# A change to a kernel

A Trainium2 kernel in Tile. Each change is traced through the code before it is run; then its result is given, and at the end why.

## The inputs

From the reference program:

~~~python
D_MODEL = 1024
BATCH = 1
SEQ = 512
DEPTH = 1
HEAD_DIM = 64
N_FOX_HEADS = 8
N_NSA_HEADS = 8
N_NSA_KV = 2
NSA_GROUP = N_NSA_HEADS // N_NSA_KV
FOX_WIDTH = N_FOX_HEADS * HEAD_DIM
NSA_WIDTH = N_NSA_HEADS * HEAD_DIM
MIX_WIDTH = FOX_WIDTH + NSA_WIDTH
KV_WIDTH = N_NSA_KV * HEAD_DIM
CMP_LEN = 32
CMP_STRIDE = 16
CMP_HIDDEN = 256
SEL_LEN = 64
SEL_TOPK = 16
WINDOW = 512
Q_BLOCK = 128
SEL_Q_BLOCK = 64
D_FF = 4 * D_MODEL
ROPE_THETA = 10000.0
EPS = 1e-6
NEG = -1e30
FORCE_BONUS = 1e4
IN_SIZES = [FOX_WIDTH, FOX_WIDTH, FOX_WIDTH, N_FOX_HEADS,
            NSA_WIDTH,
            KV_WIDTH, KV_WIDTH,
            KV_WIDTH, KV_WIDTH,
            KV_WIDTH, KV_WIDTH,
            3 * N_NSA_HEADS]
N_IN = sum(IN_SIZES)
kernel_name = "hymba_fox_nsa_hybrid_layer"
_drawn_inputs = setup_inputs
def setup_inputs(seed: int = 0) -> dict:
    key = jax.random.key(seed)
    ks = jax.random.split(key, 24)
    nrm = lambda k, shape, fan: jax.random.normal(k, shape, jnp.float32) * (fan ** -0.5)
    gain = lambda k, shape: 1.0 + 0.02 * jax.random.normal(k, shape, jnp.float32)
    small = lambda k, shape: 0.01 * jax.random.normal(k, shape, jnp.float32)
    L = DEPTH
    return {
        "x": jax.random.normal(ks[0], (BATCH, SEQ, D_MODEL), jnp.float32),
        "g_attn": gain(ks[1], (L, D_MODEL)),
        "w_in": nrm(ks[2], (L, D_MODEL, N_IN), D_MODEL),
        "b_f": jax.random.uniform(ks[3], (L, N_FOX_HEADS), jnp.float32, 1.0, 5.0),
        "b_gate": small(ks[4], (L, 3 * N_NSA_HEADS)),
        "cmpk_pe": 0.1 * jax.random.normal(ks[5], (L, CMP_LEN, HEAD_DIM), jnp.float32),
        "cmpk_w1": nrm(ks[6], (L, CMP_LEN * HEAD_DIM, CMP_HIDDEN), CMP_LEN * HEAD_DIM),
        "cmpk_b1": small(ks[7], (L, CMP_HIDDEN)),
        "cmpk_w2": nrm(ks[8], (L, CMP_HIDDEN, HEAD_DIM), CMP_HIDDEN),
        "cmpk_b2": small(ks[9], (L, HEAD_DIM)),
        "cmpv_pe": 0.1 * jax.random.normal(ks[10], (L, CMP_LEN, HEAD_DIM), jnp.float32),
        "cmpv_w1": nrm(ks[11], (L, CMP_LEN * HEAD_DIM, CMP_HIDDEN), CMP_LEN * HEAD_DIM),
        "cmpv_b1": small(ks[12], (L, CMP_HIDDEN)),
        "cmpv_w2": nrm(ks[13], (L, CMP_HIDDEN, HEAD_DIM), CMP_HIDDEN),
        "cmpv_b2": small(ks[14], (L, HEAD_DIM)),
        "g_fox": gain(ks[15], (L, FOX_WIDTH)),
        "g_nsa": gain(ks[16], (L, NSA_WIDTH)),
        "w_out": nrm(ks[17], (L, MIX_WIDTH, D_MODEL), MIX_WIDTH),
        "g_mlp": gain(ks[18], (L, D_MODEL)),
        "w_up": nrm(ks[19], (L, D_MODEL, D_FF), D_MODEL),
        "w_down": nrm(ks[20], (L, D_FF, D_MODEL), D_FF),
        "g_final": gain(ks[21], (D_MODEL,)),
    }
def setup_inputs(seed=0):
    import zlib
    import numpy as np
    out = dict(_drawn_inputs(seed))
    spreads = {}
    factors = {'b_gate': 22.968,
     'cmpk_pe': 4.236,
     'cmpk_b1': 29.959,
     'cmpk_b2': 22.641,
     'cmpv_b1': 7.964,
     'cmpv_b2': 4.281,
     'g_fox': 70.728,
     'g_nsa': 72.661,
     'g_mlp': 14.045,
     'g_final': 21.904}
    for name, (base, spread) in spreads.items():
        noise = np.random.default_rng([zlib.crc32(name.encode()), seed]).standard_normal(out[name].shape)
        drawn = base * np.exp(spread * noise) if base else spread * noise
        out[name] = __import__('jax').numpy.asarray(drawn.astype(out[name].dtype))
    for name, factor in factors.items():
        out[name] = (out[name] * factor).astype(out[name].dtype)
    return out
~~~

## The kernel

This version passes the check below. Parts that the changes do not touch are left out, as marked.

~~~python
import math
from collections import deque
from contextlib import ExitStack
import numpy as np
import concourse.bass as bass
import concourse.tile as tile
from concourse import mybir
F32 = mybir.dt.float32
F32R = mybir.dt.float32r
AF = mybir.ActivationFunctionType
ALU = mybir.AluOpType
P = 128
D = 1024
S = 512
NT = 4
NK = 8
DH = 64
NSTK = 20
NWARM = 10
ON_POOL = {5, 8, 11, 14, 17} | set(range(22, 34))
BIG = 1e30
EPS = 1e-6
GELU_C = math.sqrt(2.0 / math.pi)
C_GA, C_GM, C_GF, C_GN, C_BFG, C_PEK, C_PEV, C_SEL = 0, 8, 16, 20, 24, 25, 41, 57
C_ID = 72
C_MASK = C_ID + 128
C_MC = C_MASK + 512
C_CQ = C_MC + 128
C_CK = C_CQ + 512
C_CC = C_CK + 512
C_B1 = C_CC + 128
C_B2 = C_B1 + 512
C_W2 = C_B2 + 128
C_END = C_W2 + 256
def hybrid_layer(tc, x, xT, wp, wfg, cst, gfin, out):
    nc = tc.nc
    uid = [0]
    def nm(s):
        uid[0] += 1
        return f"{s}_{uid[0]}"
    def f32(ap):
        return ap.bitcast(F32)
    stacks = {}
    def open_pool(name, side, **kw):
        stacks[name] = ExitStack()
        return stacks[name].enter_context(tc.tile_pool(name=name, bufs=1, side=side, reuse_waits="tile", **kw))
    def close_pool(*names):
        for n in names:
            stacks.pop(n).close()
    order = tc.manual_schedule(engines={mybir.EngineType.PE})
    order.__enter__()
    nc.scalar.preload_act_table_set("natural_log_exp_and_others")
# ... lines 53 to 59 left out
    psp = psum.enter_context(tc.tile_pool(name="psp", bufs=1, space=bass.MemoryType.PSUM))
    n_banks = {"S": 2, "T": 2, "O": 2, "acc": 2}
    def stk(n, dt=F32R):
        return pp.tile([P, S], dt, tag="stk", name=nm(n), bufs=NSTK)
    def big(n, dt=F32R):
        return xp.tile([P, 8, S], dt, tag="big", name=nm(n), bufs=2)
    def t6(n, shape, dt=F32):
        return atp.tile(shape, dt, tag="t6", name=nm(n), bufs=4)
    def t8(n, dt=F32R):
        return atp.tile([P, 4, S], dt, tag="t8", name=nm(n), bufs=2)
    def w2k(n, dt=F32):
        return atp.tile([P, S], dt, tag="w2", name=nm(n), bufs=4)
    def bank(tag):
        return psp.tile([P, 512], F32, tag=tag, name=nm(tag), bufs=n_banks[tag])
    def sub(eng, o, a, b):
        eng.tensor_tensor(o, a, b, op=ALU.subtract)
    next_piece = [0]
    class Ring:
        def __init__(self, pool, nh, nr):
            self.pool, self.nh, self.nr, self.queue = pool, nh, nr, deque()
        def load(self, parts=1, before=None):
            i = next_piece[0]
            next_piece[0] += 1
            raw = self.pool.tile([P, 1024], F32, tag="wr", name=nm("wr"), bufs=self.nr)
            hi = self.pool.tile([P, 1024], F32R, tag="wh", name=nm("wh"), bufs=self.nh)
            lo = self.pool.tile([P, 1024], F32R, tag="wl", name=nm("wl"), bufs=self.nh)
            for k in range(parts):
                if before is not None:
                    before(k)
                c = slice(k * 1024 // parts, (k + 1) * 1024 // parts)
                nc.sync.dma_start(raw[:, c], wp[i, :, c])
                nc.scalar.activation(hi[:, c], raw[:, c], AF.Copy)
                sub(nc.gpsimd if i in ON_POOL else nc.vector, lo[:, c], raw[:, c], f32(hi[:, c]))
            return hi, lo
        def piece(self):
            if not self.queue:
                self.ahead()
            return self.queue.popleft()
        def ahead(self, n=1):
            for _ in range(n):
                self.queue.append(self.load())
    ring = Ring(rp, 3, 2)
    def mm3(ps, lh, ll, rh, rl, first, last):
        nc.tensor.matmul(ps, lh, rh, start=first, stop=False)
        nc.tensor.matmul(ps, ll, rh, start=False, stop=False)
        nc.tensor.matmul(ps, lh, rl, start=False, stop=last)
    def rsqrt(ss, scale, n, rname):
        v = cp.tile([P, n], F32, tag=f"rv{n}", name=nm("rv"), bufs=2)
        r = cp.tile([P, n], F32, tag=rname, name=nm(rname))
        t = cp.tile([P, n], F32, tag=f"rt{n}", name=nm("rt"), bufs=2)
        nc.vector.tensor_scalar(v, ss, scale, EPS, op0=ALU.mult, op1=ALU.add)
        nc.scalar.activation(t, v, AF.Ln)
        nc.scalar.activation(r, t, AF.Exp, scale=-0.5)
        nc.vector.tensor_mul(t, r, r)
        nc.vector.tensor_mul(t, t, v)
        nc.vector.tensor_scalar(t, t, -0.5, 1.5, op0=ALU.mult, op1=ALU.add)
        nc.vector.tensor_mul(r, r, t)
        return r
    warm = w2k("warm")[:, 0:P]
    nc.gpsimd.memset(warm, 0.0)
    ps = bank("acc")
    for _ in range(NWARM):
        nc.tensor.matmul(ps[:, 0:P], warm, warm, start=True, stop=True)
    c1 = cp.tile([P, C_ID], F32, name="c1")
# ... lines 124 to 127 left out
    pek, pev = c1[:, C_PEK:C_PEK + 16], c1[:, C_PEV:C_PEV + 16]
    xh, xl = big("xh"), big("xl")
    def load_x(k0, n):
        raw = t6("xr", [P, 2, S])
        nc.sync.dma_start(raw[:, 0:n, :], xT[:, k0:k0 + n, :])
        for k in range(n):
            kt = k0 + k
            nc.scalar.activation(xh[:, kt, :], raw[:, k, :], AF.Copy, scale=ga[:, kt:kt + 1])
            nc.vector.scalar_tensor_tensor(xl[:, kt, :], raw[:, k, :], ga[:, kt:kt + 1], f32(xh[:, kt, :]),
                                           op0=ALU.mult, op1=ALU.subtract)
    def natural_group(tags, first=False, between=None):
        banks = [bank(t) for t in tags]
        for m in range(4):
            if first and m == 0:
                wh, wl = ring.load(parts=2, before=lambda k: load_x(k, 1))
            else:
                if first:
                    load_x(2 * m, 2)
                wh, wl = ring.piece()
            if not first:
                ring.ahead()
            for k in range(2):
                kt = 2 * m + k
                for tb in range(NT):
                    tok = slice(tb * P, tb * P + P)
                    cols = slice(k * 512, k * 512 + 512)
                    mm3(banks[tb], xh[:, kt, tok], xl[:, kt, tok], wh[:, cols], wl[:, cols], kt == 0, kt == 7)
            if between is not None:
                between(m)
        return banks
    def trans_unit(ps, wh, wl, m, kts=range(NK)):
        for kt in kts:
            cols = slice(kt * m, kt * m + m)
            mm3(ps, wh[:, cols], wl[:, cols], xh[:, kt, :], xl[:, kt, :], kt == 0, kt == 7)
    q_banks = natural_group(["S", "S", "O", "O"], first=True)
    c2 = cp.tile([P, C_CQ - C_ID], F32, name="c2")
# ... lines 164 to 169 left out
    ssx = cp.tile([P, NT], F32, name="ssx")
    for tb in range(NT):
# ... lines 172 to 175 left out
    rb = xp.tile([P, S], F32, name="rb")
# ... lines 177 to 181 left out
    def rope(outt, ps, tab, tb, nh, dup=False):
# ... lines 183 to 193 left out
        nc.gpsimd.tensor_tensor(outt, t1, t2, op=ALU.add)
    def q_stack(A, B, src, eng=None):
        nc.scalar.activation(A[0:64, :], src[0:64, :], AF.Copy)
        nc.scalar.activation(B[64:128, :], src[64:128, :], AF.Copy)
        sub(eng or nc.vector, A[64:128, :], src[0:64, :], f32(A[0:64, :]))
        sub(eng or nc.vector, B[0:64, :], src[64:128, :], f32(B[64:128, :]))
    qn = t8("qn", F32).rearrange("p t (h d) -> p t h d", d=64)
    for tb in range(NT):
        rope(qn[:, tb], q_banks[tb], cq, tb, 8)
    QS = [stk("qs") for h in range(8)]
    def norm_row():
        ps = bank("T")
        for tb in range(NT):
            nc.tensor.transpose(ps[:, tb * P:tb * P + P], r1[:, tb:tb + 1].to_broadcast([P, P]), ident)
        nc.scalar.activation(rb, ps, AF.Copy)
    c3 = t6("c3", [P, C_END - C_CC])
    nc.sync.dma_start(c3, cst[:, C_CC:C_END])
    def cc(a, n):
        return c3[:, a - C_CC:a - C_CC + n]
    raw = rp.tile([P, 1024], F32, tag="wr", name=nm("wr"), bufs=2)[:, 0:256].rearrange("p (k c) -> p k c", k=NK)
# ... lines 214 to 217 left out
    XX = []
# ... lines 219 to 221 left out
        ps = bank(("acc", "T")[i])
# ... lines 223 to 233 left out
    def q_trans(m):
        for pr in (2 * m, 2 * m + 1):
            ps = bank("T")
            for tb in range(NT):
                nc.tensor.transpose(ps[:, tb * P:tb * P + P], qn[:, tb, 2 * pr:2 * pr + 2, :].rearrange("p h d -> p (h d)"), ident)
            q_stack(QS[2 * pr], QS[2 * pr + 1], ps)
    psfg = bank("acc")
    for kt in range(NK):
# ... lines 242 to 249 left out
    nc.scalar.activation(zl, zfg, AF.Exp, scale=-1.0)
    gt = cp.tile([P, NT, 24], F32, name="gt")
    def gate_trans():
        pg = bank("S")
        for tb in range(NT):
            nc.tensor.transpose(pg[:, tb * 32:tb * 32 + 32], zl[:, tb * P:tb * P + P], ident[0:32, 0:32])
        pgv = pg[:, 0:128].rearrange("p (t j) -> p t j", t=NT)
        nc.vector.tensor_scalar(gt, pgv[:, :, 8:32], 1e38, 1.0, op0=ALU.min, op1=ALU.add)
        nc.vector.reciprocal(gt, gt)
    cs = cp.tile([64, S], F32R, name="cs")
    az = w2k("az")[0:8, :]
    ones = cp.tile([8, 1], F32, name="ones")
# ... lines 262 to 264 left out
    nc.scalar.activation(az, az, AF.Exp, scale=-1.0)
    nc.scalar.activation(az, az, AF.Ln, bias=1.0)
    nc.vector.scalar_tensor_tensor(az, zf, 0.0, az, op0=ALU.min, op1=ALU.subtract)
    cf = w2k("cf")[0:64, :]
    nc.gpsimd.memset(cf, 0.0)
    nc.vector.tensor_tensor_scan(out=cf[0:8, :], data0=ones.to_broadcast([8, S]), data1=az, initial=0.0, op0=ALU.mult, op1=ALU.add)
    nc.scalar.activation(cs, cf, AF.Copy)
    nc.vector.tensor_sub(cs[32:40, :], cf[0:8, :], f32(cs[0:8, :]))
    hbu = stk("hbu", F32)
    hb, hu = hbu[:, 0:256], hbu[:, 256:512]
    def cmp_in(which):
# ... lines 276 to 278 left out
        t = XX[which]
        nc.gpsimd.memset(xf[:, :, :, 31:32], 0.0)
        for g in range(2):
            src = bass.AP(tensor=t.tensor, offset=t[:, g, 0:1].offset, ap=[list(t.ap[0]), [1, 16], [8, 31]])
            nc.vector.tensor_tensor(xf[:, :, g, 0:31], src, pe.unsqueeze(2).to_broadcast([P, 16, 31]), op=ALU.add)
        xv = xf.rearrange("p l g n -> p l (g n)")
        nc.scalar.activation(ch[:, :, 0:64], xv, AF.Copy)
        sub(nc.vector, ch[:, :, 64:128], xv, f32(ch[:, :, 0:64]))
        return ch
    CH = [cmp_in(0)]
    cbank = {}
    def cmp_first(m):
        which = m // 2
        if m % 2 == 0:
            cbank[which] = bank("acc")
        ps = cbank[which][:, 0:256]
        for a in range(2):
            wh, wl = ring.piece()
            ring.ahead()
            for k in range(4):
                kt = 8 * (m % 2) + 4 * a + k
# ... lines 300 to 302 left out
        if m % 2 == 1:
            hs = hb[64 * which:64 * which + 64, :]
            t = w2k("hl")[0:64, 0:256]
            nc.scalar.activation(t, ps[64:128, :], AF.Copy)
            nc.vector.tensor_tensor(t, ps[0:64, :], t, op=ALU.add)
            nc.vector.tensor_tensor(hs, t, cc(C_B1 + 256 * which, 256)[0:64, :], op=ALU.add)
    def with_kv(m):
        if m < 2:
            q_trans(m)
        if m == 1:
            CH.append(cmp_in(1))
        cmp_first(m)
    kv_banks = natural_group(["S", "S", "O", "O"], between=with_kv)
    kn = t8("kn", F32).rearrange("p t (h a d) -> p t h a d", a=2, d=64)
    VN = pp.tile([P, NT, 4, P], F32R, name="VN")
    for tb in range(NT):
        rope(kn[:, tb], kv_banks[tb], ck, tb, 4, dup=True)
        v = kv_banks[tb][:, 256:512].rearrange("p (h d) -> p h d", d=64)
        nc.scalar.activation(VN[:, tb, :, 0:64], v, AF.Copy, scale=r1[:, tb:tb + 1])
        nc.vector.scalar_tensor_tensor(VN[:, tb, :, 64:128], v, r1[:, tb:tb + 1], f32(VN[:, tb, :, 0:64]),
                                       op0=ALU.mult, op1=ALU.subtract)
    nc.vector.tensor_mul(hu, hb, hb)
    nc.vector.scalar_tensor_tensor(hu, hu, 1.0 / 0.044715, hb, op0=ALU.add, op1=ALU.mult)
    nc.scalar.activation(hu, hu, AF.Exp, scale=-2.0 * GELU_C * 0.044715)
    nc.vector.tensor_scalar(hu, hu, 1e38, 1.0, op0=ALU.min, op1=ALU.add)
    nc.vector.reciprocal(hu, hu)
    nc.vector.tensor_mul(hb, hb, hu)
    w2hl = stk("w2hl").rearrange("p (a k d) -> p a k d", a=2, k=4)
    w2h, w2l = w2hl[:, 0], w2hl[:, 1]
    w2v = cc(C_W2, 256).rearrange("p (k d) -> p k d", k=4)
    nc.scalar.activation(w2h, w2v, AF.Copy)
    sub(nc.gpsimd, w2l, w2v, f32(w2h))
    KC = pp.tile([P, 2, 64], F32R, name="KC")
    VC = pp.tile([P, 2, P], F32R, name="VC")
    hh = pp.tile([P, 2, 64], F32R, name="hh")
    hl = pp.tile([P, 2, 64], F32R, name="hl")
    vhh, vhl = [stk(n).rearrange("p (k g h n) -> p k g h n", k=2, g=2, h=4) for n in ("vhh", "vhl")]
    cmps = {}
    def cmp_hidden():
        pt = bank("S")
        for k in range(2):
            nc.tensor.transpose(pt[:, P * k:P * k + P], hb[:, P * k:P * k + P], ident)
        ptv = pt[:, 0:256].rearrange("p (k w j) -> p k w j", k=2, w=2)
        nc.scalar.activation(hh, ptv[:, :, 0, :], AF.Copy)
        nc.vector.tensor_sub(hl, ptv[:, :, 0, :], f32(hh))
        for k in range(2):
            v = ptv[:, k, 1, :].rearrange("p (g n) -> p g n", g=2).unsqueeze(2).to_broadcast([P, 2, 4, 32])
            nc.scalar.activation(vhh[:, k], v, AF.Copy)
            nc.vector.tensor_sub(vhl[:, k], v, f32(vhh[:, k]))
    def cmp_second():
        pk = bank("S")
        for k in range(2):
            mm3(pk[0:64, 0:64], hh[:, k, :], hl[:, k, :], w2h[:, k, :], w2l[:, k, :], k == 0, k == 1)
        for g in range(2):
            for k in range(2):
                mm3(pk[:, 64 + 64 * g:128 + 64 * g], vhh[:, k, g].rearrange("p h n -> p (h n)"),
                    vhl[:, k, g].rearrange("p h n -> p (h n)"), w2h[:, 2 + k, :], w2l[:, 2 + k, :], k == 0, k == 1)
        kt_ = w2k("kcn")
        kc, kr, k2 = [kt_[0:64, 64 * i:64 * i + 64] for i in range(3)]
        kd = kt_[0:64, 256:384].rearrange("p (a d) -> p a d", a=2)
        vf = kt_[:, 384:512].rearrange("p (g d) -> p g d", g=2)
        nc.vector.tensor_tensor(kc, pk[0:64, 0:64], cc(C_B2, 64)[0:64, :], op=ALU.add)
        nc.vector.tensor_tensor(vf, pk[:, 64:192].rearrange("p (g d) -> p g d", g=2),
                                cc(C_B2 + 64, 64).unsqueeze(1).to_broadcast([P, 2, 64]), op=ALU.add)
        tab = cc(C_CC, 128)[0:64, :]
        nc.vector.tensor_mul(kr, kc, tab[:, 0:64])
        nc.vector.tensor_mul(k2[:, 0:32], kc[:, 32:64], tab[:, 64:96])
        nc.vector.tensor_mul(k2[:, 32:64], kc[:, 0:32], tab[:, 96:128])
        nc.vector.tensor_tensor(kd, kr.unsqueeze(1).to_broadcast([64, 2, 64]), k2.unsqueeze(1).to_broadcast([64, 2, 64]), op=ALU.add)
        nc.scalar.activation(VC[:, :, 0:64], vf, AF.Copy)
        nc.vector.tensor_sub(VC[:, :, 64:128], vf, f32(VC[:, :, 0:64]))
        cmps["kd"] = kd
    def cmp_keys():
        pt2 = bank("S")
        nc.tensor.transpose(pt2[:, 0:64], cmps["kd"].rearrange("p a d -> p (a d)"), ident[0:64, 0:64])
        pv = pt2[:, 0:64].rearrange("p (g n) -> p g n", g=2)
        nc.scalar.activation(KC[:, :, 0:32], pv, AF.Copy)
        nc.vector.tensor_sub(KC[:, :, 32:64], pv, f32(KC[:, :, 0:32]))
    KH = [stk("kh") for i in range(4)]
    KL = [stk("kl") for i in range(4)]
    def k_trans(i):
        ps = bank("S")
        for tb in range(NT):
            nc.tensor.transpose(ps[:, tb * P:tb * P + P], kn[:, tb, i].rearrange("p a d -> p (a d)"), ident)
        nc.scalar.activation(KH[i], ps, AF.Copy)
        nc.vector.tensor_sub(KL[i], ps, f32(KH[i]))
    def with_vf(m):
        if m == 1:
            gate_trans()
            cmp_hidden()
        if m == 2:
            cmp_second()
            k_trans(0)
            k_trans(1)
        if m == 3:
            cmp_keys()
            k_trans(2)
            k_trans(3)
    VF = fvp.tile([P, NT, 8, P], F32R, name="VF")
    vf_banks = natural_group(["T", "T", "acc", "acc"], between=with_vf)
    for tb in (3, 0, 1, 2):
        v = vf_banks[tb].rearrange("p (h d) -> p h d", d=64)
        nc.scalar.activation(VF[:, tb, :, 0:64], v, AF.Copy, scale=r1[:, tb:tb + 1])
        nc.vector.scalar_tensor_tensor(VF[:, tb, :, 64:128], v, r1[:, tb:tb + 1], f32(VF[:, tb, :, 0:64]),
                                       op0=ALU.mult, op1=ALU.subtract)
    def cmp_scores(g):
        pc = []
        for qq in range(2):
            ps = bank("S")
            for a in range(2):
                qb = 2 * qq + a
                for h in range(4):
                    c = (a * 4 + h) * 64
                    nc.tensor.matmul(ps[:, c:c + 64], QS[4 * g + h][:, qb * P:qb * P + P], KC[:, g, :],
                                     start=True, stop=True)
            pv = ps.rearrange("p (a h j n) -> p a h j n", a=2, h=4, j=2)
            s = w2k("cs")[:, 0:256].rearrange("p (a h n) -> p a h n", a=2, h=4)
            for a in range(2):
                nc.vector.tensor_tensor(s[:, a], pv[:, a, :, 0, :], mc[:, 2 * qq + a, :].unsqueeze(1).to_broadcast([P, 4, 32]), op=ALU.add)
                nc.vector.tensor_tensor(s[:, a], pv[:, a, :, 1, :], s[:, a], op=ALU.add)
            m = cp.tile([P, 8], F32, tag="cm", name=nm("cm"), bufs=2)
            sv = s.rearrange("p a h n -> p (a h) n")
            nc.vector.tensor_reduce(m, sv, axis=mybir.AxisListType.X, op=ALU.min)
            nc.vector.tensor_scalar(m, m, 1e20, None, op0=ALU.min)
            nc.vector.tensor_tensor(sv, sv, m.unsqueeze(2).to_broadcast([P, 8, 32]), op=ALU.subtract)
            nc.scalar.activation(s, s, AF.Exp, scale=-1.0)
            pc.append((s, sv, m))
        return pc
    def cmp_norm(g, pc):
        for qq, (s, sv, m) in enumerate(pc):
            nc.vector.tensor_reduce(m, sv, axis=mybir.AxisListType.X, op=ALU.add)
            nc.vector.tensor_scalar(m, m, 0.5, None, op0=ALU.max)
            nc.vector.reciprocal(m, m)
            gv = gt[:, 2 * qq:2 * qq + 2, 12 * g:12 * g + 12].rearrange("p a (h c) -> p a h c", c=3)[:, :, :, 0]
            mv = m.rearrange("p (a h) -> p a h", a=2)
            nc.vector.tensor_tensor(mv, mv, gv, op=ALU.mult)
            nc.vector.tensor_tensor(sv, sv, m.unsqueeze(2).to_broadcast([P, 8, 32]), op=ALU.mult)
    def cmp_trans(pc):
        pt = bank("T")
        for qb in range(NT):
            nc.tensor.transpose(pt[:, qb * P:qb * P + P], pc[qb // 2][0][:, qb % 2].rearrange("p h n -> p (h n)"), ident)
        ch = stk("pch")
        cl = stk("pcl")
        nc.scalar.activation(ch, pt, AF.Copy)
        nc.vector.tensor_sub(cl, pt, f32(ch))
        return ch, cl
    cmp_p, cmp_t, o_bank = {}, {}, {}
    class Job:
        def __init__(self, q, kh, kl, v, bias, gate):
            self.q, self.q2, self.kh, self.kl, self.v, self.bias, self.gate = q, q, kh, kl, v, bias, gate
        def score(self, i):
            w = P * (i + 1)
            if i == 0:
                self.ps, self.p, self.st = [], [], []
            if i != 1:
                self.sb = bank("S")
            ps = self.sb[:, P:P + w] if i == 1 else self.sb[:, 0:w]
            qs = slice(i * P, i * P + P)
            nc.tensor.matmul(ps, self.q[:, qs], self.kh[:, 0:w], start=True, stop=False)
            nc.tensor.matmul(ps, self.q2[:, qs], self.kl[:, 0:w], start=False, stop=True)
            self.ps.append(ps)
        def soft(self, i):
            self.p.append(atp.tile([P, P * (i + 1)], F32, tag=f"sp{i}", name=nm("sp"), bufs=2))
            self.st.append(atp.tile([P, 3], F32, tag="st", name=nm("st"), bufs=16))
            m, den = self.st[i][:, 0:1], self.st[i][:, 1:2]
            nc.vector.tensor_tensor_reduce(out=self.p[i], in0=self.ps[i], in1=self.bias(i), scale=1.0, scalar=1e35,
                                           op0=ALU.add, op1=ALU.min, accum_out=m)
            nc.scalar.activation(self.p[i], self.p[i], AF.Exp, bias=m, scale=-1.0, accum_out=den)
        def norm(self, i):
            den, rs = self.st[i][:, 1:2], self.st[i][:, 2:3]
            nc.vector.reciprocal(rs, den)
            g = 1.0 if self.gate is None else self.gate(i)
            nc.gpsimd.tensor_scalar(self.p[i], self.p[i], rs, g, op0=ALU.mult, op1=ALU.mult)
        def trans(self, i):
            if i == 0:
                self.th = t6("pth", [P, 13 * P], F32R)
                self.tl = t6("ptl", [P, 13 * P], F32R)
                self.pt = []
            n = i + 1
            if i != 1:
                self.tb = bank("T")
            pt = self.tb[:, P:3 * P] if i == 1 else self.tb[:, 0:P * n]
            for j in range(n):
                nc.tensor.transpose(pt[:, j * P:j * P + P], self.p[i][:, j * P:j * P + P], ident)
            self.pt.append(pt.rearrange("p (n c) -> p n c", n=n))
        def blocks(self, t, i):
            if i == 0:
                return t[:, 0:P].unsqueeze(1)
            return bass.AP(tensor=t.tensor, offset=t[:, i * P:i * P + 1].offset,
                           ap=[list(t.ap[0]), [3 * P, i + 1], [1, P]])
        def hi(self, i):
            nc.scalar.activation(self.blocks(self.th, i), self.pt[i], AF.Copy)
        def lo(self, i):
            sub(nc.vector, self.blocks(self.tl, i), self.pt[i], self.blocks(f32(self.th[:, :]), i))
        def pv(self, o, part, first, last):
            t = (self.th, self.tl)[part]
            for j in range(NT):
                nc.tensor.matmul(o[:, j * P:S], self.v(j), t[:, 4 * j * P:(3 * j + NT) * P],
                                 start=first and part == 0 and j == 0, stop=last and part == 1 and j == NT - 1)
    class Out:
        def __init__(self, y, g):
            self.y, self.g, self.acc = y, g, None
        def copy(self, h, o):
            self.t = w2k("ot")[0:64, :]
            nc.scalar.activation(self.t, o[64:128, :], AF.Copy)
        def add(self, h, o):
            if h % 2 == 0:
                self.o = w2k("oo")
            r = slice(64 * (h % 2), 64 * (h % 2) + 64)
            nc.vector.tensor_tensor(self.o[r, :], o[0:64, :], self.t, op=ALU.add)
        def pair(self, h):
            pr = h // 2
            g = self.g[:, pr:pr + 1]
            nc.scalar.activation(self.y[0][:, pr, :], self.o, AF.Copy, scale=g)
            t = w2k("sq")
            nc.scalar.activation(t, self.o, AF.Square)
            nc.vector.scalar_tensor_tensor(self.y[1][:, pr, :], self.o, g, f32(self.y[0][:, pr, :]),
                                           op0=ALU.mult, op1=ALU.subtract)
            if self.acc is not None:
                (nc.vector if pr == 3 else nc.gpsimd).tensor_tensor(t, t, self.acc, op=ALU.add)
            self.acc = t
        def head(self, h, o):
            self.copy(h, o)
            self.add(h, o)
            if h % 2 == 1:
                self.pair(h)
        def r(self, rname):
            ps = bank("T")
            for tb in range(NT):
                nc.tensor.matmul(ps[:, 2 * tb:2 * tb + 2], self.acc[:, tb * P:tb * P + P], onesc, start=True, stop=True)
            return rsqrt(ps[:, 0:8].rearrange("p (t a) -> p t a", a=2)[:, :, 0], 1.0 / 512, NT, rname)
    onesc = cp.tile([P, 2], F32, name="onesc")
    nc.gpsimd.memset(onesc, 1.0)
    nsa = Out([t8("yTn", F32R) for _ in range(2)], gn)
    TQ, TK = {}, {}
    later = []
    def pair_unit(i):
        w = ring.piece()
        ps = bank("acc")
        for kt in range(NK):
            trans_unit(ps, *w, P, (kt,))
            if kt == 4:
                ring.ahead()
            if kt == NK - 1:
                pr = i // 2
                if i % 2:
                    TK[pr] = stk("tk", F32)
                    nc.vector.tensor_tensor(TK[pr], ps, rb, op=ALU.mult)
                else:
                    t, hi = stk("tq"), stk("tqh")
                    TQ[pr] = hi, t
                    nc.vector.scalar_tensor_tensor(f32(t), ps, -0.125, rb, op0=ALU.mult, op1=ALU.mult)
                    nc.scalar.activation(hi, f32(t), AF.Copy)
                    later.append((t, hi))
            yield
    nbias = [maskn[:, 384 - P * i:512] for i in range(NT)]
    jobs = []
    for h in range(8):
        for br in range(2):
            kv = 2 * br + h // 4
            def gate(i, h=h, br=br):
                return gt[:, i, 3 * h + 1 + br:3 * h + 2 + br]
            jobs.append(Job(QS[h], KH[kv], KL[kv], lambda j, kv=kv: VN[:, j, kv, :],
                            lambda i: nbias[i], gate))
    fst, fc = {}, {}
    class FoxJob(Job):
        def __init__(self, h):
            self.h, self.gate, self.bias = h, None, lambda i: nbias[i]
            self.v = lambda j: VF[:, j, h, :]
        def prep(self):
            r, o = slice(0, 64), slice(64, 128)
            if self.h % 2:
                r, o = o, r
            hi, lo = TQ[self.h // 2]
            tk = TK[self.h // 2]
            self.q, self.kh = stk("fq"), stk("fk")
            self.q2, self.kl = F2[self.h % 2]
            nc.sync.dma_start(f32(self.q[r, :]), f32(hi[r, :]))
            nc.sync.dma_start(f32(self.q[o, :]), f32(lo[r, :]))
            nc.sync.dma_start(f32(self.q2[r, :]), f32(hi[r, :]))
            nc.scalar.activation(self.kh[r, :], tk[r, :], AF.Copy)
            nc.sync.dma_start(f32(self.kh[o, :]), f32(self.kh[r, :]))
            sub(nc.gpsimd, self.kl[r, :], tk[r, :], f32(self.kh[r, :]))
            for k in range(2):
                nc.sync.dma_start(f32(self.kl[o.start + k:o.start + k + 1, :]), f32(cs[32 * k + self.h:32 * k + self.h + 1, :]))
    jobs += [FoxJob(h) for h in range(8)]
    F2 = [[pp.tile([P, S], F32R, name=f"f2{n}{p}") for n in "qk"] for p in range(2)]
    t = w2k("f2c")
    nc.gpsimd.memset(t, 0.0)
    for p in range(2):
        o = slice(64 - 64 * p, 128 - 64 * p)
        nc.scalar.activation(F2[p][1][o, :], t[o, :], AF.Copy)
    for p in range(2):
        o = 64 - 64 * p
        nc.gpsimd.memset(t[o:o + 2, :], 1.0)
        nc.scalar.activation(F2[p][0][o:o + 64, :], t[o:o + 64, :], AF.Copy)
    def wout_unit(ps, y, w, kts, tok, half):
        for kt in kts:
            wh, wl = w[kt // 2]
            cols = slice(512 * (kt % 2), 512 * (kt % 2) + 512)
            mm3(ps, y[0][:, kt, tok], y[1][:, kt, tok], wh[:, cols], wl[:, cols], kt == 0, kt == 3)
    def tokens(tb):
        return slice(tb * P, tb * P + P)
    NJ = 16
    def nsa_units():
        for u in range(8):
            half, tb = u // 4, u % 4
            if tb == 0:
                w = [ring.piece() for _ in range(2)]
            ps = bank("acc")
            for kt in range(4):
                wout_unit(ps, nsa.y, w, (kt,), tokens(tb), half)
                if kt == 3:
                    xr = fc["xr"][:, tb, 512 * half:512 * half + 512]
                    nc.vector.scalar_tensor_tensor(xr, ps, fc["rn"][:, tb:tb + 1], xr, op0=ALU.mult, op1=ALU.add)
                yield
    def all_units():
        for i in range(8):
            yield from pair_unit(i)
        yield from nsa_units()
    units = all_units()
    def fill(n=1):
        for _ in range(n):
            next(units, None)
    heads = []
    def finish(h):
        g = h // 4
        r = slice(32 * (h % 4), 32 * (h % 4) + 32)
        for k in range(2):
            nc.tensor.matmul(o_bank[h], VC[r, g, :], cmp_t[g][k][r, :], start=False, stop=k == 1,
                             tile_position=(32 * (h % 4), 0))
        heads.append((nsa, h, o_bank[h]))
    def pv(s, part):
        if s >= NJ:
            if part == 0:
                o_bank[s] = bank("O")
            jobs[s].pv(o_bank[s], part, True, True)
            if part == 1:
                heads.append((fc["fox"], s - NJ, o_bank[s]))
            return
        h = s // 2
        if s % 2 == 0 and part == 0:
            o_bank[h] = bank("O")
        jobs[s].pv(o_bank[h], part, s % 2 == 0, False)
        if s % 2 == 1 and part == 1:
            finish(h)
    n = len(jobs)
    everything = tc.manual_schedule(engines={mybir.EngineType.DVE, mybir.EngineType.Activation, mybir.EngineType.Pool})
    everything.__enter__()
    for s in range(n + 1):
        new = jobs[s] if s < n else None
        old = jobs[s - 1] if s > 0 else None
        ready, heads[:] = list(heads), []
        if s == NJ:
            fc["xr"] = big("xr", F32).rearrange("p (t a) s -> p t (a s)", t=NT)
            nc.sync.dma_start(fc["xr"], x.rearrange("(t p) d -> p t d", p=P))
        if s == NJ + 1:
            y = big("yTf")
            fc["fox"] = Out([y[:, 0:4, :], y[:, 4:8, :]], gf)
        for to, h, o in ready:
            to.copy(h, o)
        if new:
            new.score(0)
            new.score(1)
            new.soft(0)
            new.soft(1)
            new.score(2)
            new.soft(2)
        for to, h, o in ready:
            to.add(h, o)
        fill()
        if new:
            new.norm(0)
            new.norm(1)
        if old:
            old.trans(0)
            old.trans(1)
            old.hi(0)
            old.hi(1)
        if new:
            new.score(3)
            new.soft(3)
        fill()
        if old:
            old.lo(0)
            old.lo(1)
        if s in (1, 9):
            cmp_norm(s // 8, cmp_p[s // 8])
        if new:
            new.norm(2)
        if old:
            old.trans(2)
            old.hi(2)
        for to, h, o in ready:
            if h % 2:
                to.pair(h)
        if s >= 2:
            pv(s - 2, 0)
        if old:
            old.lo(2)
        if new:
            new.norm(3)
        if s == NJ + 2:
            fc["rn"] = nsa.r("rn")
        if NJ - 1 <= s < NJ + 7:
            jobs[s + 1].prep()
        fill()
        if s not in (1, 3, 5, 7, 8, 9, 11):
            fill()
        if old:
            old.trans(3)
            old.hi(3)
        if s >= 2:
            pv(s - 2, 1)
        if old:
            old.lo(3)
        for t, hi in later:
            sub(nc.vector, t, f32(t), f32(hi))
        later.clear()
        if s in (0, 8):
            cmp_p[s // 8] = cmp_scores(s // 8)
        if s in (1, 9):
            cmp_t[s // 8] = cmp_trans(cmp_p[s // 8])
    fox = fc["fox"]
    for to, h, o in heads:
        to.head(h, o)
    heads.clear()
    everything.__exit__(None, None, None)
    wf = [ring.piece() for _ in range(2)]
    fill(4)
    banks = [bank(t) for t in ("S", "S", "acc", "acc")]
    for c in range(12):
        if c == 3:
            pv(n - 1, 0)
        if c == 5:
            pv(n - 1, 1)
            fc["fox"].head(7, o_bank[n - 1])
        wout_unit(banks[c % 4], fox.y, wf, (c // 4,), tokens(c % 4), 0)
    close_pool("att", "foxv")
    hp = open_pool("hp", "right")
    h1 = hp.tile([P, NT, D], F32, name="h1")
    ssh = cp.tile([P, NT, 2], F32, name="ssh")
    up = open_pool("up", "right")
    uh = up.tile([P, NK, S], F32R, name="uh")
    ul = up.tile([P, NK, S], F32R, name="ul")
    def wout_evac(ps, tb, half):
        cols = slice(512 * half, 512 * half + 512)
        nc.vector.scalar_tensor_tensor(h1[:, tb, cols], ps, rf[:, tb:tb + 1], fc["xr"][:, tb, cols], op0=ALU.mult, op1=ALU.add)
        jk = up.tile([P, S], F32, tag="jk", name=nm("jk"), bufs=2)
        nc.scalar.activation(jk, h1[:, tb, cols], AF.Square, accum_out=ssh[:, tb, half:half + 1])
    def mlp_in(kt):
        ps = bank("T")
        for tb in range(NT):
            nc.tensor.transpose(ps[:, tb * P:tb * P + P], h1[:, tb, kt * P:kt * P + P], ident)
        nc.scalar.activation(uh[:, kt, :], ps, AF.Copy, scale=gm[:, kt:kt + 1])
        nc.vector.scalar_tensor_tensor(ul[:, kt, :], ps, gm[:, kt:kt + 1], f32(uh[:, kt, :]),
                                       op0=ALU.mult, op1=ALU.subtract)
    def up_mm(ps, w, kts):
        for kt in kts:
            cols = slice(kt * P, kt * P + P)
            mm3(ps, w[0][:, cols], w[1][:, cols], uh[:, kt, :], ul[:, kt, :], kt == 0, kt == 7)
    for tb in range(NT):
        wout_unit(banks[tb], fox.y, wf, (3,), tokens(tb), 0)
    wf = [ring.piece() for _ in range(2)]
    for tb in range(NT):
        ps = bank("OOTS"[tb])
        wout_unit(ps, fox.y, wf, range(4), tokens(tb), 1)
        if tb == 0:
            rf = fox.r("rf")
# ... lines 772 to 779 left out
    early = []
    for i, t in enumerate(("acc", "acc", "S")):
        w = ring.piece()
        ps = bank(t)
        early.append((w, ps))
        for kt in range(4):
            up_mm(ps, w, (kt,))
            if i == 0 or (i == 1 and kt == 1):
                mlp_in(min(4 + kt, 7)) if i == 0 and kt < 4 else None
    close_pool("xs", "pp")
    r2p = open_pool("ring2", "left")
    mp = open_pool("mp", "left")
    ring2 = Ring(r2p, 6, 3)
    def mlp_piece():
        return (ring if next_piece[0] % 9 < 3 else ring2).piece()
    ssum = cp.tile([P, NT], F32, name="ssum")
    nc.vector.tensor_tensor(ssum, ssh[:, :, 0], ssh[:, :, 1], op=ALU.add)
    r2 = rsqrt(ssum, 1.0 / D, NT, "r2")
    r2s = cp.tile([P, NT], F32, name="r2s")
    nc.vector.tensor_mul(r2s, r2, r2)
    gfb = mp.tile([P, D], F32, name="gfb")
    nc.sync.dma_start(gfb, gfin.to_broadcast([P, D]))
    sso = cp.tile([P, NT, 2], F32, name="sso")
    ss1 = cp.tile([P, NT], F32, name="ss1")
    tags = ["S", "O", "T", "acc"]
    un = [0]
    def nbank():
        un[0] += 1
        return bank(tags[un[0] % 4])
    for e in range(8):
        ah = mp.tile([P, 4, S], F32R, tag="ah", name=nm("ah"), bufs=2)
        al = mp.tile([P, 4, S], F32R, tag="al", name=nm("al"), bufs=2)
        for f in range(4):
            if early:
                w, ps = early.pop(0)
                up_mm(ps, w, range(4, NK))
            else:
                w, ps = mlp_piece(), nbank()
                up_mm(ps, w, range(NK))
            t = mp.tile([P, S], F32, tag="mt", name=nm("mt"), bufs=2)
            a = mp.tile([P, S], F32, tag="ma", name=nm("ma"), bufs=2)
            nc.scalar.activation(t, ps, AF.Relu)
            nc.scalar.activation(ah[:, f, :], t, AF.Square)
            nc.gpsimd.tensor_tensor(a, t, t, op=ALU.mult)
            nc.vector.tensor_sub(al[:, f, :], a, f32(ah[:, f, :]))
        wd = [mlp_piece() for _ in range(4)]
        for tb in range(NT):
            pss = [nbank() for _ in range(2)]
            tok = tokens(tb)
            for fs in ((0, 1, 2), (3,)) if tb == 0 else ((0, 1, 2, 3),):
                for half in range(2):
                    cols = slice(512 * half, 512 * half + 512)
                    for f in fs:
                        mm3(pss[half], ah[:, f, tok], al[:, f, tok], wd[f][0][:, cols], wd[f][1][:, cols], f == 0, f == 3)
            for half in range(2):
                ps = pss[half]
                cols = slice(512 * half, 512 * half + 512)
                nc.vector.scalar_tensor_tensor(h1[:, tb, cols], ps, r2s[:, tb:tb + 1], h1[:, tb, cols],
                                               op0=ALU.mult, op1=ALU.add)
                if e == 7:
                    jo = mp.tile([P, S], F32, tag="mt", name=nm("jo"), bufs=2)
                    nc.scalar.activation(jo, h1[:, tb, cols], AF.Square, accum_out=sso[:, tb, half:half + 1])
            if e == 7:
                nc.vector.tensor_tensor(ss1[:, tb:tb + 1], sso[:, tb, 0:1], sso[:, tb, 1:2], op=ALU.add)
                r3 = rsqrt(ss1[:, tb:tb + 1], 1.0 / D, 1, f"r3{tb}")
                for half in range(2):
                    cols = slice(512 * half, 512 * half + 512)
                    ob = mp.tile([P, S], F32, tag="ob", name=nm("ob"), bufs=4)
                    nc.vector.scalar_tensor_tensor(ob, h1[:, tb, cols], r3, gfb[:, cols], op0=ALU.mult, op1=ALU.mult)
                    nc.sync.dma_start(out[tb * P:tb * P + P, cols], ob)
    order.__exit__(None, None, None)
    psum.close()
    close_pool("up", "hp", "ringA", "mp", "ring2", "cp")
def _pieces(w_in, w1k, w1v, w_out, w_up, w_down):
# ... lines 854 to 856 left out
    def kmajor(w):
        n = w.shape[1]
        k = 1024 // n
        return [w[m * k * P:(m + 1) * k * P].reshape(k, P, n).transpose(1, 0, 2).reshape(P, k * n)
                for m in range(w.shape[0] // (k * P))]
    kv = np.concatenate([cols["ks"], cols["kw"], cols["vs"], cols["vw"]], 1)
    ps = kmajor(cols["qn"]) + kmajor(cols["kc"]) + kmajor(cols["vc"])
# ... lines 864 to 866 left out
    ps += kmajor(cols["vf"])
    for pr in range(4):
        for n in ("qf", "kf"):
            ps += kmajor(cols[n][:, pr * P:pr * P + P])
# ... lines 871 to 898 left out
    def tab(pos):
        ang = pos.astype(np.float32)[:, None] * inv[None, :]
        co, si = np.cos(ang), np.sin(ang)
        return np.concatenate([co, co, -si, si], 1).astype(np.float32)
# ... lines 903 to 917 left out
def _arrays(i):
    x = np.ascontiguousarray(i["x"][0])
    wp, wfg = _pieces(i["w_in"][0], i["cmpk_w1"][0], i["cmpv_w1"][0], i["w_out"][0], i["w_up"][0], i["w_down"][0])
    return {
        "x_d": x,
        "xT_d": np.ascontiguousarray(x.T.reshape(NK, P, S).transpose(1, 0, 2)),
        "wp_d": wp,
        "wfg_d": wfg,
        "cst_d": _consts(i),
        "gfin_d": np.ascontiguousarray(i["g_final"].reshape(1, D)),
    }
def kernel(**inputs):
    import concourse.bacc as bacc
    from concourse.bass_utils import run_bass_kernel_spmd
    arrays = _arrays({k: np.asarray(v) for k, v in inputs.items()})
    nc = bacc.Bacc("TRN2", target_bir_lowering=False, num_devices=1)
    args = [nc.dram_tensor(k, a.shape, F32, kind="ExternalInput").ap() for k, a in arrays.items()]
    o = nc.dram_tensor("out_d", (S, D), F32, kind="ExternalOutput").ap()
    with tile.TileContext(nc) as tc:
        hybrid_layer(tc, *args, o)
    r = run_bass_kernel_spmd(nc, [arrays], core_ids=[0])
    return r.results[0]["out_d"].reshape(1, S, D)
~~~

## The check

Each version is built for the chip and then run in the instruction-level simulator with its race detector on. The run must end, and the outputs must be finite and agree with the reference within bounds. A version can fail by a data race, a semaphore race, a deadlock, NaN or inf, wrong values, a read of memory that it has not written, or a refusal by the build. The simulator fills memory that was never written with NaN and refuses most reads of bytes that still belong to an earlier tile. Tile gives a tile its slot at its first write; tiles of one tag take their slots in the order in which the code first writes them, while other ready work may be reordered; a deadlock over slots is found when the kernel is built.

## Change 1, to the kernel above

~~~diff
--- before.py
+++ after.py
@@ -17,7 +17,7 @@
 DH = 64
 NSTK = 20
 NWARM = 10
-ON_POOL = {5, 8, 11, 14, 17} | set(range(22, 34))
+ON_POOL = {5, 8, 11, 14, 17} | set(range(22, 32))
 BIG = 1e30
 EPS = 1e-6
 GELU_C = math.sqrt(2.0 / math.pi)
@@ -407,8 +407,9 @@
                                        op0=ALU.mult, op1=ALU.subtract)
     def cmp_scores(g):
         pc = []
+        both = stk("cs", F32)
         for qq in range(2):
-            ps = bank("S")
+            ps = bank(("acc", "O")[qq])
             for a in range(2):
                 qb = 2 * qq + a
                 for h in range(4):
@@ -416,7 +417,7 @@
                     nc.tensor.matmul(ps[:, c:c + 64], QS[4 * g + h][:, qb * P:qb * P + P], KC[:, g, :],
                                      start=True, stop=True)
             pv = ps.rearrange("p (a h j n) -> p a h j n", a=2, h=4, j=2)
-            s = w2k("cs")[:, 0:256].rearrange("p (a h n) -> p a h n", a=2, h=4)
+            s = both[:, 256 * qq:256 * qq + 256].rearrange("p (a h n) -> p a h n", a=2, h=4)
             for a in range(2):
                 nc.vector.tensor_tensor(s[:, a], pv[:, a, :, 0, :], mc[:, 2 * qq + a, :].unsqueeze(1).to_broadcast([P, 4, 32]), op=ALU.add)
                 nc.vector.tensor_tensor(s[:, a], pv[:, a, :, 1, :], s[:, a], op=ALU.add)
@@ -513,13 +514,15 @@
         def pair(self, h):
             pr = h // 2
             g = self.g[:, pr:pr + 1]
-            nc.scalar.activation(self.y[0][:, pr, :], self.o, AF.Copy, scale=g)
             t = w2k("sq")
             nc.scalar.activation(t, self.o, AF.Square)
+            if pr == 3:
+                nc.vector.tensor_tensor(t, t, self.acc, op=ALU.add)
+            nc.scalar.activation(self.y[0][:, pr, :], self.o, AF.Copy, scale=g)
             nc.vector.scalar_tensor_tensor(self.y[1][:, pr, :], self.o, g, f32(self.y[0][:, pr, :]),
                                            op0=ALU.mult, op1=ALU.subtract)
-            if self.acc is not None:
-                (nc.vector if pr == 3 else nc.gpsimd).tensor_tensor(t, t, self.acc, op=ALU.add)
+            if 0 < pr < 3:
+                nc.gpsimd.tensor_tensor(t, t, self.acc, op=ALU.add)
             self.acc = t
         def head(self, h, o):
             self.copy(h, o)
@@ -605,13 +608,16 @@
         return slice(tb * P, tb * P + P)
     NJ = 16
     def nsa_units():
+        w = [ring.piece() for _ in range(2)]
         for u in range(8):
             half, tb = u // 4, u % 4
-            if tb == 0:
+            if u == 4:
                 w = [ring.piece() for _ in range(2)]
             ps = bank("acc")
             for kt in range(4):
                 wout_unit(ps, nsa.y, w, (kt,), tokens(tb), half)
+                if (tb, kt) in ((1, 0), (3, 1)):
+                    ring.ahead()
                 if kt == 3:
                     xr = fc["xr"][:, tb, 512 * half:512 * half + 512]
                     nc.vector.scalar_tensor_tensor(xr, ps, fc["rn"][:, tb:tb + 1], xr, op0=ALU.mult, op1=ALU.add)
@@ -647,7 +653,8 @@
         if s % 2 == 1 and part == 1:
             finish(h)
     n = len(jobs)
-    everything = tc.manual_schedule(engines={mybir.EngineType.DVE, mybir.EngineType.Activation, mybir.EngineType.Pool})
+    everything = tc.manual_schedule(engines={mybir.EngineType.DVE, mybir.EngineType.Activation, mybir.EngineType.Pool,
+                                               mybir.EngineType.SP})
     everything.__enter__()
     for s in range(n + 1):
         new = jobs[s] if s < n else None
@@ -671,9 +678,6 @@
         for to, h, o in ready:
             to.add(h, o)
         fill()
-        if new:
-            new.norm(0)
-            new.norm(1)
         if old:
             old.trans(0)
             old.trans(1)
@@ -682,32 +686,31 @@
         if new:
             new.score(3)
             new.soft(3)
-        fill()
+        if NJ - 1 <= s < NJ + 7:
+            jobs[s + 1].prep()
         if old:
             old.lo(0)
             old.lo(1)
-        if s in (1, 9):
-            cmp_norm(s // 8, cmp_p[s // 8])
         if new:
-            new.norm(2)
+            new.norm(0)
+            new.norm(1)
+        fill()
         if old:
             old.trans(2)
             old.hi(2)
-        for to, h, o in ready:
-            if h % 2:
-                to.pair(h)
         if s >= 2:
             pv(s - 2, 0)
         if old:
             old.lo(2)
+        for to, h, o in ready:
+            if h % 2:
+                to.pair(h)
         if new:
-            new.norm(3)
+            new.norm(2)
+        fill()
         if s == NJ + 2:
             fc["rn"] = nsa.r("rn")
-        if NJ - 1 <= s < NJ + 7:
-            jobs[s + 1].prep()
-        fill()
-        if s not in (1, 3, 5, 7, 8, 9, 11):
+        if s not in (1, 2, 3, 5, 7, 8, 9, 11):
             fill()
         if old:
             old.trans(3)
@@ -716,12 +719,16 @@
             pv(s - 2, 1)
         if old:
             old.lo(3)
+        if new:
+            new.norm(3)
         for t, hi in later:
             sub(nc.vector, t, f32(t), f32(hi))
         later.clear()
         if s in (0, 8):
             cmp_p[s // 8] = cmp_scores(s // 8)
         if s in (1, 9):
+            cmp_norm(s // 8, cmp_p[s // 8])
+        if s in (2, 10):
             cmp_t[s // 8] = cmp_trans(cmp_p[s // 8])
     fox = fc["fox"]
     for to, h, o in heads:
~~~

### Trace

1. The diff, hunk by hunk.
- `ON_POOL`: pieces 32 and 33 take their `lo` subtraction on DVE instead of Pool.
- `cmp_scores`: both score tiles become halves of one `stk("cs", F32)`. The banks move from tag "S" to "acc" and "O".
- `pair`: the square comes first, the DVE add for `pr == 3` moves up, and the Pool add is kept for pr 1 and 2.
- `nsa_units`: the first two pieces are taken before the loop, the next two at `u == 4`. `ring.ahead()` is called at (tb,kt) = (1,0) and (3,1).
- `everything`: SP joins the engines in manual order.
- Loop body: `norm`, `pair`, `fill` and `prep` move. One `fill` goes at s=2. `cmp_norm` moves to the end of s=1 and 9, `cmp_trans` to the end of s=2 and 10.

2. ON_POOL. Either engine may run that SBUF-to-SBUF subtraction. No bytes change. Closed.

3. `cmp_scores` shapes. `both` is [P,512] fp32 and each qq takes 256 columns, so the halves are disjoint. `ps` is read by VectorE, one PSUM input per instruction, with `s` in SBUF. Legal.

4. Banks of `cmp_scores`. Does "acc" (2 slots) have room? At the end of s=0 four fills have run, so pair unit 0 holds one "acc" and the second is free once `vf_banks` are evacuated. At the end of s=8 the fills are 4+3+3+3+4+3+4+3+3 = 30, inside pair unit 3, so again one is held. For "O": at s=0 no `o_bank` exists. At s=8 `o_bank[3]` is live, and `o_bank[2]` was read by `copy` and `add` at the top of s=8. Room in both.

5. "stk", 20 slots. At the end of s=2: 8 QS, 4 KH, 4 KL, TQ's two tiles (fill 8 is the first fill of s=2) and "cs". QS[0]'s last reader is job 1's `score(3)` at s=1, so it is already free. That is 18. The transposes that read "cs" precede the write of `pch`, so `pch` and `pcl` fit. At s=15: QS[7], four K tiles, `pch`/`pcl`, TQ0-2 and TK0-2 (9), and `fq`/`fk` make 18. TQ3 at fill 56 makes 20. Just fits.

6. `cmp_t` readers. `finish(0)` runs at s=3 through `pv(1, 1)`, and `cmp_t[0]` is set at the end of s=2. `finish(4)` runs at s=11, and `cmp_t[1]` is set at s=10. `cmp_norm` at s=1 precedes `cmp_trans` at s=2. Closed by those lines.

7. `pair`. For pr=3, `t` is squared and then `self.acc` is added. For pr 0 the add is skipped, as before. `nsa.r("rn")` at s=18 comes after the `pair` loop of that iteration (h=7 finished at s=17). The sum is the same.

8. Fill counts. Each iteration has three fills, plus one when s is not in (1,2,3,5,7,8,9,11). s=0..14 gives 45+7 = 52. After s=15 it is 56, after s=16 60, after s=17 64. The pair units take 64, so `nsa_units` starts with the first fill of s=18 and its kt=3 is the fourth, after `fc["rn"]` is set. s=18..24 gives 28, and `fill(4)` gives 96. No KeyError.

9. Ring, 3 hi/lo slots. Call the nsa pieces X, Y, A, B. A is loaded after u1 kt0, into the slot of pair 7's weights. B is loaded after u3 kt1, X's last reader, since `w[0]` serves kt 0 and 1. C, the first fox piece, is loaded at u5 kt0, when Y has been free since u3 kt3. D, at `wf`, waits for u7 kt1, which needs nothing of D. No cycle.

10. sp, st, "S" and "T". `p[i]` of job s is last read by `trans(i)` at s+1, and two slots per tag suffice. "T" runs trans 0/1, trans 2, rn, trans 3. `lo(0)` and `lo(1)` precede rn, and `lo(2)` precedes `trans(3)`. Closed.

11. SP in manual order. All `nc.sync.dma_start` calls inside `everything` now issue in code order, and a DMA that waits for its slot holds back those written after it. Is any destination slot still read by code-later work? At the top of s=16:
`fc["xr"] = big("xr", F32)...` then `nc.sync.dma_start(fc["xr"], x...)`.
Tag "big" has `bufs=2`, and both slots belong to `xh` and `xl`.

12. When are `xh` and `xl` last read? `pair_unit` calls `trans_unit`, which multiplies `xh[:, kt, :]` and `xl[:, kt, :]`. By step 8 pair unit 7 is fills 57 to 64: four in s=16 and four in s=17. Every kt reads both tiles, and kt=7 is fill 64, the last fill of s=17. Neither slot can be released before that matmul.

13. What sits behind the `xr` DMA on SP? In s=16, `jobs[s + 1].prep()` is `jobs[17].prep()`, whose first DMA is `nc.sync.dma_start(f32(self.q[r, :]), f32(hi[r, :]))`. It comes after the `xr` DMA in code, so also on SP. At the top of s=17 `new.score(0)` for job 17 reads `self.q` on PE.

14. Does PE have to run that score before fill 64? PE is under `order`, the outer manual schedule, still open. In s=17 `score(0)` precedes all four fills. The cycle: `xr` DMA waits for the release of `xh` or `xl`; that waits for fill 64; PE order puts fill 64 behind job 17's `score(0)`; that waits for `prep`'s DMA into `q`; SP order puts that DMA behind the `xr` DMA. Nothing breaks it.

15. Was the same wait harmless before? SP was outside the manual engines, so the `xr` DMA could be issued after `prep`'s DMAs, once the slot came free. Moving `prep` earlier within s=16 does not put it ahead of the top-of-iteration DMA. `yTf` at s=17 is first written by a ScalarE `pair` at s=20, so it adds nothing.

16. Weighing. Slot counts, banks, piece order and moved readers close. The `xr` DMA at s=16 on an in-order SP queue forms a cycle with PE's fixed order that holds on every schedule, and a cycle over slots is found at build. Forecast: the build should report a deadlock around tag "big" before any value is computed.

Verdict before the run: it deadlocks (chance of passing: 5 in 100).

### Result

The version deadlocked.

~~~text
DeadlockException: Deadlock detected!
Tile xr_503_2462 (needed by I-2463, InstDMACopy from kernel.py::665) is waiting for a slot of tag 'big' of pool 'xs' (bufs=2); all of that tag's slots are held by xh_3_94, xl_4_95.
If the tiles on a line above must be live at the same time, raise bufs= for their tag or give some of them another tag.
  line 943, in kernel: with tile.TileContext(nc) as tc:
~~~

## Trying a fix

Steps 11 to 14 found this fault: the message's `xr_503_2462`, written by the DMA I-2463 at kernel.py line 665, waits for a "big" slot (bufs=2), and `xh_3_94` and `xl_4_95` are the two holders. The try moves the first write of `xr` after fill 64.

~~~diff
--- before.py
+++ after.py
@@ -661,5 +661,5 @@
         old = jobs[s - 1] if s > 0 else None
         ready, heads[:] = list(heads), []
-        if s == NJ:
+        if s == NJ + 2:
             fc["xr"] = big("xr", F32).rearrange("p (t a) s -> p t (a s)", t=NT)
             nc.sync.dma_start(fc["xr"], x.rearrange("(t p) d -> p t d", p=P))
~~~

At the top of s=18 the DMA waits only for fill 64, written in s=17, and the preps of jobs 17 and 18 are already ahead of it on SP. The first reader of `xr` is fill 68, the fourth of s=18, and `yTf` is first written at s=20. Tag "stk" reaches exactly 20 at s=2 and again at s=6, so a hidden deadlock over slots is the main remaining risk; recounting found none. Chance of passing: 88 in 100.

The patched version passed the check.

The run confirms the forecast: with the `xr` DMA two iterations later, the build orders the loop and the values agree; the patched version was not run on a chip. The patch cures the fault for the check. Fill 64 bounded that load before as well, and the patch takes back no part of the change. By the code, the head of `nsa_units` would be another place. The try's count of "stk" is too high: s=2 reaches 20 only if "cs" is counted beside `pch` and `pcl`, and the transposes have read it by then, which leaves 19. At s=6 job 6's `score(3)` has already read `KH[0]` and `KL[0]` for the last time before fill 24 adds TQ1, which makes 18.

## Why change 1 failed

On a queue kept in code order, a DMA that waits for a slot holds back the DMAs behind it, so none of them may feed work that precedes the slot's release. The rule comes from `mybir.EngineType.SP` in `everything`. In the kernel before the change SP lay outside the manual engines, so `prep`'s DMAs could go first. That `prep` closes the cycle is read from the code.

On a chip. The build stops while the instructions are being ordered, so no program exists and nothing reaches a chip.

The trace in hindsight. Steps 11 to 14 decided it, and they hold. The message confirms the slot wait and its holders; that `prep`'s DMA closes the cycle comes from the code. The fill counts recount: 56 after s=15, 64 after s=17, 96 in all. Step 5's 20 "stk" tiles at s=15 are too many: `KH[1]` and `KL[1]` are last read by `score(3)` of s=14, and QS[7], `KH[3]` and `KL[3]` by `score(3)` of s=15, all before fill 56, so 15 are live. The most that the loop holds is 19, at s=2 and again at s=4 when TK0 is added, which fits. The patched version keeps the bank, "stk" and `pair` changes, so its pass settles the doubts of steps 4, 5 and 7. Step 3's one PSUM input supposes that `mc`, defined in a left-out line, lies in SBUF.

To carry over. When a DMA queue joins the engines kept in code order, check for each DMA that allocates a tile who still reads the slot's old holder, and whether a DMA written after it feeds work that must run before that last read.
